# Dilated attention, state-space scan, GLU and product-key experts, with cached decoding

A Trainium2 kernel in raw Bass, and a series of changes to it. Each change is traced through the code, then its result is given.

The sync queue loads weights and caches into reused slots of `W`, `R` and `E`, while each compute engine runs its own program and only counted semaphores order them. The tensor engine projects 576 tokens to q, k, v and u through four PSUM banks, then interleaves 32 attention units with 16 chunks of a state-space scan; the vector engine adds biases and scans, and the scalar engine does exponentials and copies. A second phase attends over eight cached sequences, with cache blocks streaming through three slots, and runs the GLU in banks 6 and 7 between those steps. The last phase projects the mixed result, normalises it, picks experts by product keys and streams their rows through a ring of eight slots.

## The inputs

The reference program's inputs, by name, type and shape:

~~~text
x_prompt: float32 [1, 512, 1024]
x_sample: float32 [8, 8, 1024]
cache_k: float32 [1, 8, 2048, 8, 64]
cache_v: float32 [1, 8, 2048, 8, 64]
state_ssm_re: float32 [1, 8, 32, 64]
state_ssm_im: float32 [1, 8, 32, 64]
p_prompt: float32 [1, 1, 512, 256]
p_sample: float32 [1, 8, 8, 256]
w_in: float32 [1, 1024, 2048]
b_in: float32 [1, 2048]
lam_re: float32 [1, 32, 64]
lam_im: float32 [1, 32, 64]
log_dt: float32 [1, 32]
ssm_b_re: float32 [1, 32, 64, 16]
ssm_b_im: float32 [1, 32, 64, 16]
ssm_c_re: float32 [1, 32, 16, 64]
ssm_c_im: float32 [1, 32, 16, 64]
ssm_d: float32 [1, 32, 16]
w_glu: float32 [1, 512, 512]
b_glu: float32 [1, 512]
g_att_out: float32 [1, 512]
g_ssm_out: float32 [1, 512]
w_out: float32 [1, 1024, 1024]
b_out: float32 [1, 1024]
ln1_g: float32 [1, 1024]
ln1_b: float32 [1, 1024]
w_pq: float32 [1, 1024, 2048]
sub_keys1: float32 [1, 128, 128]
sub_keys2: float32 [1, 128, 128]
peer_u: float32 [1, 16384, 1024]
peer_v: float32 [1, 16384, 1024]
w_ple: float32 [1, 256, 1024]
w_ple_gate: float32 [1, 1024, 1024]
ln2_g: float32 [1, 1024]
ln2_b: float32 [1, 1024]
~~~

## The kernel

This version passes the check below. Parts that the changes do not touch are left out, as marked.

~~~python
from contextlib import ExitStack
import numpy as np
import concourse.bass as bass
from concourse import mybir
F32 = mybir.dt.float32
U32 = mybir.dt.uint32
ALU = mybir.AluOpType
ACT = mybir.ActivationFunctionType
AX = mybir.AxisListType
P = 128
D = 1024
DC = D // P
AW = 512
CT = AW // P
NH, HD = 8, 64
SEQ, NB, NT = 512, 8, 8
ST = NB * NT
TOK = SEQ + ST
QB = SEQ // P
BLOCKS = QB + 1
PAST = 2048
BRANCHES = ((128, 1), (512, 4), (2048, 16))
NG, GC, NS = 32, 16, 64
SJ = NG * NS // P
COLD = (PAST - 512) // 2
NK = COLD + 512
KT = NK // P
SK = NK + ST
PLE = 256
PH, PK = 8, 16
EXP = PH * PK
NKEY = 128
ALPHA = 2.0 ** 0.25
EPS = 1e-5
RING = 8
HALF = RING // 2
PAIR = 2
STEPS = QB * EXP + EXP // 2
TWO_PI = 2.0 * np.pi
TP_HI = 6.28125
TP_LO = TWO_PI - TP_HI
WIDE = TOK // 2
ROUND = 1.5 * 2.0 ** 23
NEG = -3.0e38
def column(i, at, n):
    return slice(i * RING + at, i * RING + at + n) if isinstance(i, int) else bass.ds(i * RING + at, n)
def block_of(half_turn):
    return half_turn * HALF // EXP
def turns(engine, h0, h1, half_turn):
    if h0 % 2 and h0 < h1:
        half_turn(h0 // 2, 1)
        h0 += 1
# ... lines 53 to 59 left out
def tokens_of(b):
    return b * P, (P if b < QB else ST)
def k_turn(b):
    return 2 * b - (b > 0)
def v_turn(b):
    return 2 * b + 2 - (b == NB - 1)
CACHE_TURNS = sorted([("k", b) for b in range(NB)] + [("v", b) for b in range(NB)],
                     key=lambda x: k_turn(x[1]) if x[0] == "k" else v_turn(x[1]))
PART_SLOT = [3, 0, 1, 2]
OUT_BANK = [0, 4, 4, 0, 4]
GLU_BEFORE = {NB - 3: 0, NB - 2: 2}
GLU_AFTER = {NB - 3: 1, NB - 2: 3}
SSM_OUT_AT = NB - 4
# ... lines 73 to 77 left out
    def experts(halves):
        nonlocal turn
        end = turn + halves
        while turn < end:
            upto = min(end, (turn // block + 1) * block)
            order.append(("experts", turn, upto))
            turn = upto
# ... lines 85 to 119 left out
ORDER = order_of_work()
def build(nc, A):
    ctx = ExitStack()
    with ctx:
        def sb(name, shape, dt=F32):
            return ctx.enter_context(nc.sbuf_tensor(name, shape, dt))
        def sem(name):
            return ctx.enter_context(nc.semaphore(name))
        W = sb("W", [P, 4, 4096])
        R = sb("R", [P, 16384])
        E = sb("E", [P, 19456])
        Wf = W[:, :, :].rearrange("p a b -> p (a b)")
        def view(base, at, *dims):
            n = int(np.prod(dims))
            v = base[:, at:at + n]
            if len(dims) == 2:
                v = v.rearrange("p (a b) -> p a b", a=dims[0])
            if len(dims) == 3:
                v = v.rearrange("p (a b c) -> p a b c", a=dims[0], b=dims[1])
            return v
# ... lines 140 to 192 left out
        keysT = view(E, 19040, 2, NKEY)
        pbias = view(R, 0, NH, SEQ)
        tc = view(R, 5120, SJ, P)
        ts = view(R, 7168, SJ, P)
        tm = view(R, 9216, SJ, P)
        wt = [view(R, 11264 + 1024 * i, 1024) for i in range(4)]
        rr = [view(R, 11264 + 512 * i, 4, P) for i in range(6)]
        hh = [[view(R, 14336 + 1024 * n + 512 * c, 4, P) for c in range(2)] for n in range(2)]
        vrow = view(R, 4096, AW)
        poolt1 = view(R, 15360, SJ, ST)
        kcS = [view(R, 5120 * n, CT, NK) for n in range(3)]
        vcS = [view(R, 5120 * n, KT, AW) for n in range(3)]
        rows1 = view(R, 5120 * (v_turn(NB - 1) % 3), 3, D)
        wout = [view(R, 5120 * (k_turn(NB - 1) % 3), DC, 512), view(R, 5120 * (v_turn(NB - 2) % 3), DC, 512)]
        ring = [view(R, 2 * D * ((r + 2) % RING), 2 * D) for r in range(RING)]
        pbuf = view(Wf, 0, 2, SK)
        ptS = view(Wf, 2688, 2, KT * ST + ST)
        atok = view(Wf, 4096, 2, AW)
        qblk = view(Wf, 5120, NB, CT, ST)
        sbias = view(Wf, 7168, NK + NB * ST)
        xs = [view(Wf, 8960 + 1024 * i, SJ, ST) for i in range(2)]
# ... lines 214 to 226 left out
        bank = ctx.enter_context(nc.psum_tensor("bank", [P, 8, 512], F32))
# ... lines 228 to 255 left out
        ss_full, ss_biased, sp_exp, sp_ready, sp_turned, spt_ready, so_full, so_used = (
            sem(n) for n in ("ss_full", "ss_biased", "sp_exp", "sp_ready", "sp_turned", "spt_ready", "so_full", "so_used"))
        z_ready, glu_full, sig_ready, mixed, sq_full, ssq_ready, rms_root, rms_ready = (
            sem(n) for n in ("z_ready", "glu_full", "sig_ready", "mixed", "sq_full", "ssq_ready", "rms_root", "rms_ready"))
        out_full, out_used, var_ready, ln_root, h_ready = (
            sem(n) for n in ("out_full", "out_used", "var_ready", "ln_root", "h_ready"))
        ht_full, ht_ready, gate_full, gate_sig, gate_used = (
            sem(n) for n in ("ht_full", "ht_ready", "gate_full", "gate_sig", "gate_used"))
        alpha_set, asc_ready = sem("alpha_set"), sem("asc_ready")
        pq_full, pq_ready, s_full, s_ready, s_used = (
            sem(n) for n in ("pq_full", "pq_ready", "s_full", "s_ready", "s_used"))
        gx_ready, gexp_done, picked, packed = (sem(n) for n in ("gx_ready", "gexp_done", "picked", "packed"))
        hdup = sem("hdup")
        staged, granted, slot_free, dotted, gelued, weighed, diagonal = (
            sem(n) for n in ("staged", "granted", "slot_free", "dotted", "gelued", "weighed", "diagonal"))
# ... lines 271 to 273 left out
        PROJ = ([("q", c) for c in range(CT)] + [("k", c) for c in range(CT)]
                + [("v", b) for b in range(BLOCKS)] + [("u", c) for c in range(CT)])
        UNITS = [(qb, h) for qb in range(QB) for h in range(NH)]
        block = ctx.enter_context(nc.Block())
        @block.sync
        def _(sp):
            def load(dst, src, s):
                sp.dma_start(dst, src).then_inc(s, 16)
            def columns(w, c0, c1):
                return w.rearrange("p (c n) -> p c n", c=DC)[:, :, c0:c1]
# ... lines 284 to 301 left out
            for b in range(BLOCKS):
                t0, n = tokens_of(b)
                sp.dma_start(A["v_out"][t0:t0 + n, :], vS[0:n, b, :]).then_inc(kv_left, 16)
            sp.wait_ge(k_done, CT)
            sp.dma_start(A["k_out"], kT).then_inc(kv_left, 16)
            sp.wait_ge(proj_full, len(PROJ))
            load(sbias[0:ST], A["sbias"], in_sb)
            sp.wait_ge(sc_biased, len(UNITS))
            for n, (kind, b) in enumerate(CACHE_TURNS):
                if n == 1:
                    sp.wait_ge(y_used, 4 * QB)
                if n >= 3:
                    what, b0 = CACHE_TURNS[n - 3]
                    sp.wait_ge(ss_full if what == "k" else so_full, b0 + 1)
                if kind == "k":
                    load(kcS[n % 3], A["kc"][b][:, :, 0:NK], in_cache[n % 3])
                else:
                    load(vcS[n % 3], A["vc"][b][:, 0:KT, :], in_cache[n % 3])
                if n == 5:
                    sp.wait_ge(sbu_full, 2)
                    load(glu, A["glu"], in_glu)
            sp.wait_ge(glu_full, CT)
            load(W[:, 3, :], A["w_pq"][0], in_pq[0])
            sp.wait_ge(ss_full, NB)
            load(wout[0], A["w_out"][0].rearrange("p (c n) -> p c n", c=DC), in_out[0])
            sp.wait_ge(so_full, NB - 1)
            load(wout[1], A["w_out"][1].rearrange("p (c n) -> p c n", c=DC), in_out[1])
            sp.wait_ge(kv_left, 16 * (BLOCKS + 1))
            sp.wait_ge(qblk_set, 1)
            sp.wait_ge(sy_used, 1)
            for b in range(BLOCKS):
                t0, n = tokens_of(b)
                load(hS[0:n, b, :], A["x_rows"][t0:t0 + n, :], in_xr)
            load(keysT, A["keysT"], in_keys)
            sp.wait_ge(so_full, NB)
            load(rows1, A["rows1"], in_rows1)
            load(W[:, 0, :], A["w_pq"][1], in_pq[1])
            sp.wait_ge(so_turned, NB)
            load(W[:, 1, :], A["w_pq"][2], in_pq[2])
            sp.wait_ge(sq_full, 1)
            load(W[:, 2, :], A["w_pq"][3], in_pq[3])
            sp.wait_ge(out_full, BLOCKS)
            load(rows2, A["rows2"], in_rows2)
            sp.wait_ge(hs_ready, 4 * QB + 1)
            sp.dma_start(A["stp_out"], sm[:, 14:16, :]).then_inc(outs, 16)
            for c in range(2):
                sp.dma_start(A["sts_out"][:, c], xs_last[c]).then_inc(outs, 16)
            sp.wait_ge(h_ready, BLOCKS)
            sp.dma_start(hS[ST:P, QB, :], hS[0:ST, QB, :]).then_inc(hdup, 16)
            sp.wait_ge(picked, 4 * BLOCKS)
            c0 = QB * EXP
# ... lines 353 to 366 left out
        def _(pool):
            n_link = [0]
            def link(ins):
                n_link[0] += 1
                ins.then_inc(pool_chain, 1)
                pool.wait_ge(pool_chain, n_link[0])
            nc.gpsimd.memset(ones[:, :], 1.0).then_inc(ones_set, 1)
            pool.wait_ge(proj_full, len(PROJ))
            nc.gpsimd.memset(qblk.rearrange("p a b c -> p (a b c)"), 0.0).then_inc(qblk_zero, 1)
            def wide(k, n):
                return sm[:, k, :].unsqueeze(2).broadcast_to([P, SJ, n])
            pool.wait_ge(at_done, QB)
            nc.gpsimd.memset(oS, 0.0).then_inc(os_zero, 1)
            pool.wait_ge(tables_done, 1)
# ... lines 381 to 417 left out
        def _(pe):
            mm = nc.tensor.matmul
            pe.wait_ge(in_x, 16)
            def wait_used(n):
                kind, c = PROJ[n]
                pe.wait_ge({"q": q_done, "k": k_done, "v": v_done, "u": u_done}[kind], c + 1)
            for n, (kind, c) in enumerate(PROJ):
                part = "qkvu".index(kind)
                if n == 0:
                    pe.wait_ge(in_w_first, 16)
                elif n == 1:
                    pe.wait_ge(in_w[0], 16)
                elif c == 0:
                    pe.wait_ge(in_w[part], 16)
                if n >= 2:
                    wait_used(n - 2)
                a = bank[:, 2 * (n % 2), :]
                w = W[:, PART_SLOT[part], :].rearrange("p (c n) -> p c n", c=DC)
                if kind == "v":
                    t0, m = tokens_of(c)
                    for k in range(DC):
                        last = mm(a[0:m], xT[:, k, t0:t0 + m], w[:, k, :], start=(k == 0), stop=(k == DC - 1))
                else:
                    for x in range(2):
                        for k in range(DC):
                            last = mm(bank[:, 2 * (n % 2) + x, 0:WIDE], w[:, k, c * P:c * P + P],
                                      xT[:, k, x * WIDE:(x + 1) * WIDE], start=(k == 0), stop=(k == DC - 1))
                last.then_inc(proj_full, 1)
            def scores(i):
                qb, h = UNITS[i]
                p0, c = 64 * (h % 2), h // 2
                if i >= 2:
                    pe.wait_ge(sc_biased, i - 1)
                mm(bank[:, i % 2, 0:P * (qb + 1)], qT[p0:p0 + 64, c, qb * P:qb * P + P],
                   kT[p0:p0 + 64, c, 0:P * (qb + 1)], start=True, stop=True).then_inc(sc_full, 1)
            def turn_probs(i):
                qb, _ = UNITS[i]
                pe.wait_ge(p_ready, i + 1)
                if i >= 2:
                    pe.wait_ge(pt_ready, i - 1)
                for k in range(qb + 1):
                    last = nc.tensor.transpose(bank[:, 2 + i % 2, k * P:k * P + P],
                                               pbuf[:, i % 2, k * P:k * P + P], ident[:, :])
                last.then_inc(p_turned, 1)
            def values(i):
                qb, h = UNITS[i]
                pe.wait_ge(pt_ready, i + 1)
                if i >= 1:
                    pe.wait_ge(o_normed, i)
                o = bank[:, 4, 0:HD]
                for k in range(qb + 1):
                    last = mm(o, ptS[:, i % 2, k * P:k * P + P], vS[:, k, h * HD:h * HD + HD],
                              start=(k == 0), stop=(k == qb))
                last.then_inc(o_full, 1)
            def turn_att(qb):
                pe.wait_ge(o_normed, NH * (qb + 1))
                pe.wait_ge(y_used, 4 * (qb + 1))
                for c in range(CT):
                    last = nc.tensor.transpose(bank[:, 5, c * P:c * P + P],
                                               atok[:, qb % 2, c * P:c * P + P], ident[:, :])
                last.then_inc(at_full, 1)
            def ssm_in(n):
                b, q = divmod(n, 4)
                if n >= 1:
                    pe.wait_ge(bu_used, n)
                for x in range(2):
                    for j in range(4):
                        last = mm(bank[:, 6 + x, j * P:j * P + P], Bt[:, 4 * q + j, x, :],
                                  uT[:, q, b * P:b * P + P], start=True, stop=True)
                last.then_inc(bu_full, 1)
            def ssm_out(n):
                q = n % 4
                pe.wait_ge(hs_ready, n + 1)
                if n >= 1:
                    pe.wait_ge(y_used, n)
                if n >= 4 and n % 4 == 0:
                    pe.wait_ge(at_done, n // 4)
                for j in range(4):
                    for x in range(2):
                        last = mm(bank[32 * j:32 * j + 32, 5, 0:P], Csc[:, 4 * q + j, x, :],
                                  hh[n % 2][x][:, j, :], start=(x == 0), stop=(x == 1),
                                  skip_group_check=True)
                last.then_inc(y_full, 1)
            pe.wait_ge(q_done, CT)
            pe.wait_ge(k_done, CT)
            pe.wait_ge(v_done, BLOCKS)
            pe.wait_ge(u_done, CT)
            pe.wait_ge(in_const, 16 * 3)
            pe.wait_ge(in_Bt, 16)
            scores(0)
            ssm_in(0)
            for i in range(len(UNITS) + 2):
                if i + 1 < len(UNITS):
                    scores(i + 1)
                if i % 2 == 1 and i // 2 + 1 < 4 * QB:
                    ssm_in(i // 2 + 1)
                if i < len(UNITS):
                    turn_probs(i)
                if 1 <= i <= len(UNITS):
                    values(i - 1)
                if i % 2 == 0 and 1 <= i // 2 <= 4 * QB:
                    ssm_out(i // 2 - 1)
                if i >= 2 and (i - 1) % NH == 0:
                    turn_att((i - 1) // NH - 1)
            def s_ssm_in(x):
                if x == 0:
                    pe.wait_ge(y_used, 4 * QB)
                else:
                    pe.wait_ge(sbu_used, 1)
                for j in range(SJ):
                    last = mm(bankf[:, 6 * 512 + j * ST:6 * 512 + (j + 1) * ST], Bt[:, j, x, :],
                              uT[:, j // 4, SEQ:TOK], start=True, stop=True)
                last.then_inc(sbu_full, 1)
# ... lines 531 to 571 left out
            def s_turn_out(b):
                pe.wait_ge(so_copied, b + 1)
                nc.tensor.transpose(bank[:, 5, P:2 * P], oS, ident[:, :]).then_inc(so_turned, 1)
            def s_ssm_out():
                pe.wait_ge(sx_ready, 1)
                pe.wait_ge(sbu_used, 2)
                for j in range(SJ):
                    p0 = 32 * (j % 4)
                    for x in range(2):
                        last = mm(bank[p0:p0 + 32, 6, (j // 4) * ST:(j // 4 + 1) * ST], Craw[:, j, x, :],
                                  xs[x][:, j, :], start=(x == 0), stop=(x == 1), skip_group_check=True)
                last.then_inc(sy_full, 1)
            def glu_tile(c):
                if c == 0:
                    pe.wait_ge(in_glu, 16)
                    pe.wait_ge(z_ready, 1)
                else:
                    pe.wait_ge(sig_ready, c)
                for x in range(2):
                    for k in range(CT):
                        last = mm(bank[:, 6 + x, 0:WIDE], glu[:, k, c * P:c * P + P],
                                  zT[:, k, x * WIDE:(x + 1) * WIDE], start=(k == 0), stop=(k == CT - 1))
                last.then_inc(glu_full, 1)
            s_ssm_in(0)
            pe.wait_ge(qblk_set, 1)
            pe.wait_ge(sc_biased, len(UNITS))
            pe.wait_ge(pt_ready, len(UNITS))
            s_scores(0)
            s_ssm_in(1)
# ... lines 601 to 643 left out
            def gate_turn(b):
                if b == 0:
                    pe.wait_ge(in_gate, 16 * 4)
                else:
                    pe.wait_ge(gate_used, 2 * b)
                turn_h(b, BLOCKS + b)
            def gate(b, half):
# ... lines 651 to 659 left out
                last.then_inc(gate_full, 1)
            def turn(b):
                turn_h(b, b)
            def ask(b, c):
# ... lines 664 to 667 left out
                if b == 0:
                    pe.wait_ge(in_pq[c], 16)
                if n >= 2:
                    pe.wait_ge(pq_ready, n - 1)
# ... lines 672 to 687 left out
            def experts(h0, h1):
# ... lines 689 to 705 left out
                turns(pe, h0, h1, half_turn)
            pe.wait_ge(at_done, QB)
            project(0)
            pe.wait_ge(so_used, NB)
# ... lines 710 to 743 left out
        def _(act):
            f = nc.scalar.activation
            n_link = [0]
            def link(ins):
                n_link[0] += 1
                ins.then_inc(act_chain, 1)
                act.wait_ge(act_chain, n_link[0])
# ... lines 751 to 755 left out
            f(sm[:, 7:9, :], sm[:, 5:7, :], ACT.Sin).then_inc(trig_done, 1)
            act.wait_ge(in_cols, 16)
            for n, (kind, c) in enumerate(PROJ):
                if kind in "ku":
                    act.wait_ge(proj_full, n + 1)
                    dst, col = (kT, 4 + c) if kind == "k" else (uT, 8 + c)
                    f(dst[:, c, :].rearrange("p (x t) -> p x t", x=2), bank[:, 2 * (n % 2):2 * (n % 2) + 2, 0:WIDE],
                      ACT.Identity, bias=cols[:, col:col + 1]).then_inc(k_done if kind == "k" else u_done, 1)
            act.wait_ge(q_done, CT)
            act.wait_ge(qblk_zero, 1)
            for c in range(CT):
                for e in range(2):
                    last = nc.scalar.copy(
                        qblk[64 * e:64 * e + 64, :, c, (2 * c + e) * NT:(2 * c + e + 1) * NT],
                        qT[64 * e:64 * e + 64, c, SEQ:TOK].rearrange("p (b t) -> p b t", t=NT))
            last.then_inc(qblk_set, 1)
            def exps(i):
                qb, _ = UNITS[i]
                n = P * (qb + 1)
                act.wait_ge(sc_biased, i + 1)
                f(pbuf[:, i % 2, 0:n], pbuf[:, i % 2, 0:n], ACT.Exp, bias=small[:, i % 2:i % 2 + 1],
                  accum_out=small[:, 4 + i % 4:5 + i % 4]).then_inc(p_ready, 1)
            def copy_pt(i):
                qb, _ = UNITS[i]
                n = P * (qb + 1)
                act.wait_ge(p_turned, i + 1)
                if i >= 2:
                    act.wait_ge(o_full, i - 1)
                nc.scalar.copy(ptS[:, i % 2, 0:n], bank[:, 2 + i % 2, 0:n]).then_inc(pt_ready, 1)
            def norm_out(i):
                qb, h = UNITS[i]
                act.wait_ge(o_full, i + 1)
                act.wait_ge(inverted, i + 1)
                if h == 0 and qb >= 2:
                    act.wait_ge(at_done, qb - 1)
                f(atok[:, qb % 2, h * HD:h * HD + HD], bank[:, 4, 0:HD], ACT.Copy,
                  scale=small[:, 12 + i % 4:13 + i % 4]).then_inc(o_normed, 1)
            def att_out(qb):
                act.wait_ge(o_normed, NH * (qb + 1))
                link(f(asc.rearrange("p a b -> p (a b)"), atok[:, qb % 2, 0:CT * ST], ACT.Square,
                       accum_out=small[:, 8 + 2 * (qb % 2):9 + 2 * (qb % 2)]))
                f(asc.rearrange("p a b -> p (a b)"), atok[:, qb % 2, CT * ST:AW], ACT.Square,
                  accum_out=small[:, 9 + 2 * (qb % 2):10 + 2 * (qb % 2)])
                act.wait_ge(at_full, qb + 1)
                for c in range(CT):
                    last = f(mixT[:, c, qb * P:qb * P + P], bank[:, 5, c * P:c * P + P], ACT.Copy,
                             scale=cols[:, 16 + c:17 + c])
                last.then_inc(at_done, 1)
            for i in range(len(UNITS) + 2):
                if i < len(UNITS):
                    exps(i)
                if i >= 2:
                    norm_out(i - 2)
                if 1 <= i <= len(UNITS):
                    copy_pt(i - 1)
                if i >= 2 and (i - 1) % NH == 0:
                    att_out((i - 1) // NH - 1)
            act.wait_ge(o_full, len(UNITS))
            for x in range(2):
                act.wait_ge(sbu_full, x + 1)
                nc.scalar.copy(xs[x].rearrange("p a b -> p (a b)"), bankf[:, 6 * 512:8 * 512]).then_inc(sbu_used, 1)
            def s_exp(b):
                act.wait_ge(ss_biased, b + 1)
                f(pbuf[0:ST, b % 2, :], pbuf[0:ST, b % 2, :], ACT.Exp, bias=small[0:ST, b % 2:b % 2 + 1],
                  accum_out=small[0:ST, 4 + b % 2:5 + b % 2]).then_inc(sp_exp, 1)
            def s_copy(b):
                act.wait_ge(sp_turned, b + 1)
                if b >= 2:
                    act.wait_ge(so_full, b - 1)
                nc.scalar.copy(ptS[:, b % 2, 0:KT * ST], bankf[:, 3 * 512:3 * 512 + KT * ST])
                nc.scalar.copy(ptS[0:ST, b % 2, KT * ST:(KT + 1) * ST],
                               bankf[0:ST, 3 * 512 + KT * ST:3 * 512 + (KT + 1) * ST]).then_inc(spt_ready, 1)
            def s_copy_out(b):
                act.wait_ge(so_full, b + 1)
                if b == 0:
                    act.wait_ge(os_zero, 1)
                else:
                    act.wait_ge(so_turned, b)
                for c in range(CT):
                    last = nc.scalar.copy(oS[32 * c:32 * c + 16], bank[32 * c:32 * c + 16, 5, 0:P])
                last.then_inc(so_copied, 1)
            def z_gelu():
                act.wait_ge(sy_used, 1)
                z = zT.rearrange("p a b -> p (a b)")
                f(z, z, ACT.Gelu_apprx_tanh).then_inc(z_ready, 1)
            def glu_gate(c):
                act.wait_ge(glu_full, c + 1)
                if c >= 2:
                    act.wait_ge(mixed, c - 1)
                f(sg[c % 2].rearrange("p (x t) -> p x t", x=2), bank[:, 6:8, 0:WIDE], ACT.Sigmoid,
                  bias=cols[:, 12 + c:13 + c]).then_inc(sig_ready, 1)
            s_exp(0)
            for b in range(NB):
                if b >= 1:
                    s_copy_out(b - 1)
                s_copy(b)
                if b - 1 in GLU_AFTER:
                    glu_gate(GLU_AFTER[b - 1])
                if b + 1 < NB:
# ... lines 855 to 869 left out
            def gate_turn(b):
                copy_ht(b, BLOCKS + b)
            def gate_out(b, half):
                _, m = tokens_of(b)
                act.wait_ge(gate_full, 2 * b + half + 1)
                if 2 * b + half >= 1:
                    act.wait_ge(gate_used, 2 * b + half)
                f(sgm[0:m], bank[0:m, 2 - 2 * half, :], ACT.Sigmoid).then_inc(gate_sig, 1)
            def turn(b):
                copy_ht(b, b)
            def ask_out(b, c):
                _, m = tokens_of(b)
                n = 4 * b + c
                act.wait_ge(pq_full, n + 1)
                if n >= 2:
                    act.wait_ge(s_full, n - 1)
                src = bank[:, (2, 0)[c % 2], :].rearrange("p (a t) -> p a t", t=P)
                dst = qpT[:, c % 2, :].rearrange("p (a t) -> p a t", t=P)
                nc.scalar.copy(dst[:, :, 0:m], src[:, :, 0:m]).then_inc(pq_ready, 1)
            def match_out(b, c):
                _, m = tokens_of(b)
                n = 4 * b + c
                act.wait_ge(s_full, n + 1)
                if n >= 2:
                    act.wait_ge(s_used, n - 1)
                nc.scalar.copy(sS[0:m, c % 2, :, :].rearrange("p a b -> p (a b)"),
                               bank[0:m, (3, 1)[c % 2], :]).then_inc(s_ready, 1)
            def cross(b, c):
                _, m = tokens_of(b)
                act.wait_ge(gx_ready, 4 * b + c + 1)
                f(gx[0:m], gx[0:m], ACT.Exp).then_inc(gexp_done, 1)
            def copy_stage(half, at):
                return nc.scalar.copy(stage[:, half, :], eall[:, at])
# ... lines 903 to 929 left out
            def ln_roots(b):
                act.wait_ge(var_ready, b + 1)
                f(rstd[:, b:b + 1], rstd[:, b:b + 1], ACT.Sqrt).then_inc(ln_root, 1)
            act.wait_ge(ssq_ready, 1)
            f(ssq[:, :, :], ssq[:, :, :], ACT.Sqrt).then_inc(rms_root, 1)
            ln_roots(0)
            ln_roots(1)
            turn(0)
            ask_out(0, 0)
            match_out(0, 0)
            cross(0, 0)
            act.wait_ge(picked, 1)
            for half in range(2):
                copy_stage(half, slice(half * HALF, half * HALF + HALF)).then_inc(staged, 1)
# ... lines 944 to 947 left out
            def finish(b):
                act.wait_ge(y_var, b + 1)
                f(lnrow[:, 2:3], lnrow[:, 1:2], ACT.Sqrt).then_inc(y_root, 1)
# ... lines 951 to 956 left out
        def _(dve):
# ... lines 958 to 961 left out
            def link(ins):
                n_link[0] += 1
                ins.then_inc(dve_chain, 1)
                dve.wait_ge(dve_chain, n_link[0])
            def mark(ins):
                n_link[0] += 1
                ins.then_inc(dve_chain, 1)
                return n_link[0]
            def after(n):
                dve.wait_ge(dve_chain, n)
            dve.wait_ge(in_lam, 16)
# ... lines 973 to 980 left out
            link(stt(th, kk, -float(TP_LO), th, ALU.mult, ALU.add))
            tsc(th, th, -3.1415925, 3.1415925, ALU.max, ALU.min).then_inc(trig_arg, 1)
            dve.wait_ge(trig_done, 1)
            dve.wait_ge(exp_done, 2)
# ... lines 985 to 995 left out
            tt(sm[:, 10, :], sm[:, 10, :], sm[:, 18, :], ALU.add)
            link(tt(sm[:, 11, :], sm[:, 11, :], sm[:, 19, :], ALU.subtract))
            tt(sm[:, 10, :], sm[:, 10, :], sm[:, 12, :], ALU.mult)
            link(tt(sm[:, 11, :], sm[:, 11, :], sm[:, 12, :], ALU.mult))
            def wide(k, n):
                return sm[:, k, :].unsqueeze(2).broadcast_to([P, SJ, n])
            def q_done_job(c):
                n = PROJ.index(("q", c))
                dve.wait_ge(proj_full, n + 1)
                tsc(qT[:, c, :].rearrange("p (x t) -> p x t", x=2), bank[:, 2 * (n % 2):2 * (n % 2) + 2, 0:WIDE],
                    cols[:, c:c + 1], HD ** -0.5, ALU.add, ALU.mult).then_inc(q_done, 1)
            dve.wait_ge(in_cols, 16)
            for c in range(CT):
                q_done_job(c)
            dve.wait_ge(in_ssm, 16 * 2)
            c4 = [w[:, 0:512].rearrange("p (a b) -> p a b", b=32) for w in wt]
            tt(c4[0], Craw[:, :, 0, :], wide(10, 32), ALU.mult)
            tt(c4[1], Craw[:, :, 1, :], wide(11, 32), ALU.mult)
            tt(c4[2], Craw[:, :, 0, :], wide(11, 32), ALU.mult)
            link(tt(c4[3], Craw[:, :, 1, :], wide(10, 32), ALU.mult))
            tt(Csc[:, :, 0, :], c4[0], c4[1], ALU.subtract)
            link(tt(c4[2], c4[2], c4[3], ALU.add))
            tsc(Csc[:, :, 1, :], c4[2], -1.0, None, ALU.mult)
# ... lines 1019 to 1025 left out
            def v_done_job(b):
                _, m = tokens_of(b)
                n = PROJ.index(("v", b))
                dve.wait_ge(proj_full, n + 1)
                tt(vS[0:m, b, :], bank[0:m, 2 * (n % 2), :], vrow[0:m], ALU.add).then_inc(v_done, 1)
# ... lines 1031 to 1051 left out
            def add_bias(i):
                qb, h = UNITS[i]
                m = P * (qb + 1)
                dve.wait_ge(sc_full, i + 1)
                if i >= 2:
                    dve.wait_ge(p_turned, i - 1)
                link(nc.vector.tensor_tensor_reduce(
                    pbuf[:, i % 2, 0:m], bank[:, i % 2, 0:m], pbias[:, h, SEQ - m:SEQ], 1.0, NEG,
                    ALU.add, ALU.max, small[:, 2 + i % 2:3 + i % 2]))
                tsc(small[:, i % 2:i % 2 + 1], small[:, 2 + i % 2:3 + i % 2], -1.0, None, ALU.mult).then_inc(sc_biased, 1)
            def invert(i):
                dve.wait_ge(p_ready, i + 1)
                nc.vector.reciprocal(small[:, 12 + i % 4:13 + i % 4], small[:, 4 + i % 4:5 + i % 4]).then_inc(
                    inverted, 1)
            def keep_squares(qb):
                dve.wait_ge(at_done, qb + 1)
                tt(ssq[:, 0, qb:qb + 1], small[:, 8 + 2 * (qb % 2):9 + 2 * (qb % 2)],
                   small[:, 9 + 2 * (qb % 2):10 + 2 * (qb % 2)], ALU.add)
            def flat(x):
                return x.rearrange("p a b -> p (a b)")
            def scan(n):
                b, q = divmod(n, 4)
                j = slice(4 * q, 4 * q + 4)
                c_, s_ = tc[:, j, :], ts[:, j, :]
                re = bank[:, 6, :].rearrange("p (a t) -> p a t", t=P)
                im = bank[:, 7, :].rearrange("p (a t) -> p a t", t=P)
                r_re, r_im, t1, t2, t3, t4 = rr
                h_re, h_im = hh[n % 2]
                dve.wait_ge(bu_full, n + 1)
                tt(t1, re, c_, ALU.mult)
                m12 = mark(tt(t2, im, s_, ALU.mult))
                tt(t3, im, c_, ALU.mult)
                tt(t4, re, s_, ALU.mult).then_inc(bu_used, 1)
                after(m12)
                m_re = mark(tt(r_re, t1, t2, ALU.add))
                dve.wait_ge(bu_used, n + 1)
                m_im = mark(tt(r_im, t3, t4, ALU.subtract))
                if b > 0:
                    after(m_re)
                    m_re = mark(tt(r_re[:, :, 0], r_re[:, :, 0], sm[:, 16, j], ALU.add))
                    after(m_im)
                    m_im = mark(tt(r_im[:, :, 0], r_im[:, :, 0], sm[:, 17, j], ALU.add))
                m = flat(tm[:, j, :])
                after(m_re)
                m_re = mark(nc.vector.tensor_tensor_scan(flat(t1), m, flat(r_re), 0.0, ALU.mult, ALU.add))
                after(m_im)
                m_im = mark(nc.vector.tensor_tensor_scan(flat(t2), m, flat(r_im), 0.0, ALU.mult, ALU.add))
                after(m_re)
                tt(r_re, t1, c_, ALU.mult)
                after(m_im)
                m_re = mark(tt(t3, t2, s_, ALU.mult))
                tt(r_im, t1, s_, ALU.mult)
                m_im = mark(tt(t4, t2, c_, ALU.mult))
                if n >= 2:
                    dve.wait_ge(y_full, n - 1)
                after(m_re)
                tt(h_re, r_re, t3, ALU.subtract)
                after(m_im)
                tt(h_im, r_im, t4, ALU.add).then_inc(hs_ready, 1)
            def carry(n):
                b, q = divmod(n, 4)
                j = slice(4 * q, 4 * q + 4)
                h_re, h_im = hh[n % 2]
                dve.wait_ge(hs_ready, n + 1)
                k = 0 if b < QB - 1 else 10
                o = 16 if b < QB - 1 else 14
                hl, hi = h_re[:, :, P - 1], h_im[:, :, P - 1]
                tt(sm[:, 18, j], hl, sm[:, k, j], ALU.mult)
                tt(sm[:, 19, j], hi, sm[:, k + 1, j], ALU.mult)
                tt(sm[:, 12, j], hl, sm[:, k + 1, j], ALU.mult)
                link(tt(sm[:, 13, j], hi, sm[:, k, j], ALU.mult))
                tt(sm[:, o, j], sm[:, 18, j], sm[:, 19, j], ALU.subtract)
                mark(tt(sm[:, o + 1, j], sm[:, 12, j], sm[:, 13, j], ALU.add))
            def skip_term(n):
                b, q = divmod(n, 4)
                dve.wait_ge(y_full, n + 1)
                stt(zT[:, q, b * P:b * P + P], uT[:, q, b * P:b * P + P], cols[:, 24 + q:25 + q],
                    bank[:, 5, 0:P], ALU.mult, ALU.add).then_inc(y_used, 1)
            dve.wait_ge(in_pb, 16)
            dve.wait_ge(u_done, CT)
            for i in range(len(UNITS) + 2):
                if i < len(UNITS):
                    add_bias(i)
                if 1 <= i <= len(UNITS):
                    invert(i - 1)
                if i % 2 == 0 and i // 2 < 4 * QB:
                    scan(i // 2)
                if i % 2 == 1 and i // 2 < 4 * QB:
                    carry(i // 2)
                if i % 2 == 1 and i // 2 >= 1:
                    skip_term(i // 2 - 1)
                if i >= 4 and (i - 3) % NH == 0:
                    keep_squares((i - 3) // NH - 1)
            keep_squares(QB - 1)
            nc.vector.tensor_copy(sm[:, 9, :], sm[:, 0, :]).then_inc(hs_ready, 1)
            def s_bias(b):
                dve.wait_ge(ss_full, b + 1)
# ... lines 1149 to 1156 left out
                link(tt(small[0:ST, 8:9], small[0:ST, 8:9], small[0:ST, 9:10], ALU.max))
                tsc(small[0:ST, b % 2:b % 2 + 1], small[0:ST, 8:9], -1.0, None, ALU.mult).then_inc(ss_biased, 1)
            def s_norm(b):
                dve.wait_ge(sp_exp, b + 1)
                link(nc.vector.reciprocal(small[0:ST, 12:13], small[0:ST, 4 + b % 2:5 + b % 2]))
                tsc(pbuf[0:ST, b % 2, :], pbuf[0:ST, b % 2, :], small[0:ST, 12:13], None, ALU.mult).then_inc(sp_ready, 1)
            def s_out(b):
                dve.wait_ge(so_turned, b + 1)
# ... lines 1165 to 1170 left out
            def s_skip_term():
                dve.wait_ge(sy_full, 1)
                for q in range(CT):
                    last = stt(zT[:, q, SEQ:TOK], uT[:, q, SEQ:TOK], cols[:, 24 + q:25 + q],
                               bank[:, 6, q * ST:(q + 1) * ST], ALU.mult, ALU.add)
                last.then_inc(sy_used, 1)
            def glu_product(c):
                dve.wait_ge(sig_ready, c + 1)
                link(tt(sg[c % 2], sg[c % 2], zT[:, c, :], ALU.mult))
                tt(sq[:, c, :], sg[c % 2], sg[c % 2], ALU.mult)
                tsc(mixT[:, CT + c, :], sg[c % 2], cols[:, 20 + c:21 + c], None, ALU.mult).then_inc(mixed, 1)
            dve.wait_ge(in_sb, 16)
            s_bias(0)
# ... lines 1184 to 1197 left out
            dve.wait_ge(so_used, NB)
            tt(asc, mixT[:, 0:CT, SEQ:TOK], mixT[:, 0:CT, SEQ:TOK], ALU.mult).then_inc(asc_ready, 1)
            dve.wait_ge(asc_ready, 1)
            for c in range(CT):
# ... lines 1202 to 1206 left out
            link(nc.vector.tensor_copy(ssq[0:ST, 0, QB:BLOCKS], bank[0:ST, 7, 8:9]))
            tsc(ssq[:, :, :], ssq[:, :, :], 1.0 / AW, EPS, ALU.mult, ALU.add).then_inc(ssq_ready, 1)
            dve.wait_ge(rms_root, 1)
            link(nc.vector.reciprocal(ssq[:, :, :], ssq[:, :, :]))
            def best16(v, i, x, m):
                link(nc.vector.max(v[:, 0:8], x))
                nc.vector.max_index(i[:, 0:8], v[:, 0:8], x)
                link(nc.vector.match_replace(sw[0:m, 0:x.shape[1]], v[:, 0:8], x, NEG))
                link(nc.vector.max(v[:, 8:16], sw[0:m, 0:x.shape[1]]))
                return nc.vector.max_index(i[:, 8:16], v[:, 8:16], sw[0:m, 0:x.shape[1]])
# ... lines 1217 to 1227 left out
            def cross(b, c):
                _, m = tokens_of(b)
                n = 4 * b + c
                dve.wait_ge(s_used, n + 1)
                for e in range(2):
                    a = tv[0:m, 2 * e, :].unsqueeze(2).broadcast_to([m, PK, PK])
                    d = tv[0:m, 2 * e + 1, :].unsqueeze(1).broadcast_to([m, PK, PK])
                    link(tt(cand[0:m, e, :].rearrange("p (a b) -> p a b", b=PK), a, d, ALU.add))
                    link(best16(sc[0:m, e, :], ci[0:m, e, :], cand[0:m, e, :], m))
                tt(gx[0:m], sc[0:m], sc[0:m, :, 0:1].broadcast_to([m, 2, PK]), ALU.subtract).then_inc(gx_ready, 1)
            def resolve(b, c):
                _, m = tokens_of(b)
# ... lines 1240 to 1267 left out
            def residual(b):
# ... lines 1269 to 1279 left out
                link(nc.vector.bn_aggr(mv[0:m, b, :], stats[0:m, :]))
                tsc(rstd[:, b:b + 1], mv[:, b, 1:2], EPS, None, ALU.add).then_inc(var_ready, 1)
            def normal(b):
                _, m = tokens_of(b)
                dve.wait_ge(ln_root, b + 1)
                link(nc.vector.reciprocal(rstd[0:m, b:b + 1], rstd[0:m, b:b + 1]))
                link(tsc(hS[0:m, b, :], hS[0:m, b, :], mv[0:m, b, 0:1], rstd[0:m, b:b + 1], ALU.subtract, ALU.mult))
                link(tt(hS[0:m, b, :], hS[0:m, b, :], rows1[0:m, 1, :], ALU.mult))
                tt(hS[0:m, b, :], hS[0:m, b, :], rows1[0:m, 2, :], ALU.add).then_inc(h_ready, 1)
# ... lines 1289 to 1291 left out
            for b in range(BLOCKS):
                residual(b)
                normal(b)
                if b == 1:
# ... lines 1296 to 1298 left out
                    resolve(0, 0)
            tsc(alpha_id, ident[:, :], ALPHA, None, ALU.mult).then_inc(alpha_set, 1)
            def experts(h0, h1):
                b = block_of(h0)
# ... lines 1303 to 1314 left out
            def gate_out(b, half):
                _, m = tokens_of(b)
                dve.wait_ge(gate_sig, 2 * b + half + 1)
                tt(gp[0:m, b % 4, half * 512:half * 512 + 512], sgm[0:m], bank[0:m, 3 - 2 * half, :],
                   ALU.mult).then_inc(gate_used, 1)
            def sum_of(b):
                _, m = tokens_of(b)
                dve.wait_ge(slot_free, RING + (EXP * (b + 1) if b < QB else STEPS))
                return bankf[0:m, (4 + 2 * (b % 2)) * 512:(6 + 2 * (b % 2)) * 512]
            def put_by(b):
                nc.vector.tensor_copy(keep, sum_of(b)).then_inc(acc_used, 1)
                dve.wait_ge(acc_used, b + 1)
            def finish(b):
# ... lines 1328 to 1339 left out
                link(nc.vector.bn_aggr(lnrow[0:m, 0:2], stats[0:m, :]))
                tsc(lnrow[:, 1:2], lnrow[:, 1:2], EPS, None, ALU.add).then_inc(y_var, 1)
                dve.wait_ge(y_root, b + 1)
                link(nc.vector.reciprocal(lnrow[:, 3:4], lnrow[:, 2:3]))
# ... lines 1344 to 1352 left out
def multiplicity(d):
    return sum(((d >= 0) & (d <= w) & (d % s == 0)).astype(np.float64) for w, s in BRANCHES)
def bias_of(d, slope):
    m = multiplicity(d)
    return np.where(m > 0, -slope * d + np.log(np.maximum(m, 1)), -1.0e30).astype(np.float32)
def tiles(w, parts):
    k, n = w.shape
    return np.ascontiguousarray(w.reshape(k // P, P, parts, n // parts).transpose(2, 1, 0, 3).reshape(parts, P, -1))
def by_channel(v):
    return v.reshape(-1, P).T
def spread(v):
    return np.broadcast_to(v, (P,) + v.shape)
def cache_order():
    r = np.arange(PAST)
    old = r < PAST - 512
    return np.concatenate([r[old & (r % 16 < NT)], r[~old], r[old & (r % 16 >= NT)]])
def layouts(i):
# ... lines 1370 to 1388 left out
    def states(v):
        return v.reshape(SJ, P).T
# ... lines 1391 to 1423 left out
    a["fold"] = np.tile(np.eye(ST, dtype=np.float32), (2, 1))
    a["iota"] = spread(np.arange(PK, dtype=np.float32))
    return {k: np.ascontiguousarray(v) for k, v in a.items()}
def kernel(**inputs):
# ... lines 1428 to 1431 left out
    A = {n: nc.dram_tensor("d_" + n, v.shape, mybir.dt.from_np(v.dtype), kind="ExternalInput").ap() for n, v in arrays.items()}
    made = {"y": (TOK, D), "k_out": (P, CT, TOK), "v_out": (TOK, AW), "stp_out": (P, 2, SJ), "sts_out": (P, 2, SJ, NB)}
    for n, shape in made.items():
        A[n] = nc.dram_tensor("d_" + n, shape, F32, kind="ExternalOutput").ap()
# ... lines 1436 to 1448 left out
~~~

## The check

Each version is built for the chip and then run in the instruction-level simulator with its race detector on. The run must end, and the outputs must be finite and agree with the reference within bounds. A version can fail by a data race (a PSUM bank conflict among them), a semaphore race, a deadlock, NaN or inf, wrong values, a read of memory that it has not written, or a refusal by the build. The simulator fills memory that was never written with NaN and refuses most reads of bytes that still belong to an earlier tile.

## Change 1, to the kernel above

~~~diff
--- before.py
+++ after.py
@@ -1002,8 +1002,9 @@
             def q_done_job(c):
                 n = PROJ.index(("q", c))
                 dve.wait_ge(proj_full, n + 1)
-                tsc(qT[:, c, :].rearrange("p (x t) -> p x t", x=2), bank[:, 2 * (n % 2):2 * (n % 2) + 2, 0:WIDE],
-                    cols[:, c:c + 1], HD ** -0.5, ALU.add, ALU.mult).then_inc(q_done, 1)
+                tsc(qT[:, c, 0:SEQ], bank[:, 2 * (n % 2), :], cols[:, c:c + 1], HD ** -0.5, ALU.add, ALU.mult)
+                tsc(qT[:, c, SEQ:TOK], bank[:, 2 * (n % 2) + 1, 0:ST], cols[:, c:c + 1], HD ** -0.5,
+                    ALU.add, ALU.mult).then_inc(q_done, 1)
             dve.wait_ge(in_cols, 16)
             for c in range(CT):
                 q_done_job(c)
~~~

`q_done_job` now fills `qT` with two operations, one reading all 512 columns of the first bank and one reading `ST` columns of the next. Two things are to be checked: whether `q_done` rises only after both reads of the banks that later projections reuse, and whether the columns read are those the projection matmuls write, for the same tokens.

The first operation has no increment; the second carries `.then_inc(q_done, 1)`. Both run on the vector engine, whose queue is strict FIFO, so `q_done` rises behind both reads. `wait_used(n - 2)` then holds the projection that reuses the two banks, and this order is sound.

The projection of a `q` tile writes `bank[:, 2 * (n % 2) + x, 0:WIDE]` for `x` in 0 and 1, with `WIDE` = 576 // 2 = 288. For `n` = 0, the first entry of `PROJ`, that is columns 0 to 287 of bank 0 for tokens 0 to 287 and columns 0 to 287 of bank 1 for tokens 288 to 575. `q_done_job(0)` now reads `bank[:, 2 * (n % 2), :]`, all 512 columns of bank 0. Columns 288 to 511, 224 of them, have no write yet, since the `v` projections that fill all 512 columns come later in `PROJ`, so this first read already takes in unwritten PSUM.

The second operation would also store tokens 288 to 351 as 512 to 575, but it comes later. A chip is harmed too: by the Trainium skill's PSUM page, a kernel starts with whatever data the previous one left there.

Verdict: it reads memory that it has not written, or goes out of bounds.

Result: the version read memory that it had not written, or went out of bounds.

~~~text
RuntimeError: Attempt to read data for psum tensor bank (id: 1) accessed memory that's partially uninitialized
~~~

## Change 2, to the kernel above

~~~diff
--- before.py
+++ after.py
@@ -801,17 +801,17 @@
                     last = f(mixT[:, c, qb * P:qb * P + P], bank[:, 5, c * P:c * P + P], ACT.Copy,
                              scale=cols[:, 16 + c:17 + c])
                 last.then_inc(at_done, 1)
-            for i in range(len(UNITS) + 2):
+            for i in range(len(UNITS) + 3):
                 if i < len(UNITS):
                     exps(i)
-                if i >= 2:
+                if 2 <= i < len(UNITS) + 2:
                     norm_out(i - 2)
                 if 1 <= i <= len(UNITS):
                     copy_pt(i - 1)
-                if i >= 2 and (i - 1) % NH == 0:
-                    att_out((i - 1) // NH - 1)
+                if i > 2 and (i - 2) % NH == 0:
+                    att_out((i - 2) // NH - 1)
             act.wait_ge(o_full, len(UNITS))
-            for x in range(2):
+            def copy_ssm_in(x):
                 act.wait_ge(sbu_full, x + 1)
                 nc.scalar.copy(xs[x].rearrange("p a b -> p (a b)"), bankf[:, 6 * 512:8 * 512]).then_inc(sbu_used, 1)
             def s_exp(b):
@@ -844,7 +844,9 @@
                     act.wait_ge(mixed, c - 1)
                 f(sg[c % 2].rearrange("p (x t) -> p x t", x=2), bank[:, 6:8, 0:WIDE], ACT.Sigmoid,
                   bias=cols[:, 12 + c:13 + c]).then_inc(sig_ready, 1)
+            copy_ssm_in(0)
             s_exp(0)
+            copy_ssm_in(1)
             for b in range(NB):
                 if b >= 1:
                     s_copy_out(b - 1)
~~~

On the scalar engine `att_out` runs one loop iteration later, and the two copies into `xs` are placed before and after `s_exp(0)`. Two things are to be checked: whether `at_done` still rises early enough for the waits in `norm_out`, `ssm_out` and `keep_squares`, and whether `s_exp(0)` can finish without the second increment of `sbu_used`.

`att_out(qb)` moves from loop index 8qb + 9 to 8qb + 10, and a range of 34 + 1 keeps index 34 for `qb` = 3. `norm_out(16)` and `norm_out(24)`, at 18 and 26, want `at_done` 1 and 2, raised by the same queue at 10 and 18. `ssm_out(4)`, at tensor index 10, wants `at_done` 1. Before `att_out(0)` the scalar queue runs `exps(10)`, `norm_out(8)` and `copy_pt(9)`; they and `at_full` 1 need `scores(10)`, `values(8)`, `turn_probs(9)` and `turn_att(0)`, all issued by tensor index 9, and `add_bias(10)`. `ssm_out(8)` and `ssm_out(12)` repeat this 8 and 16 indices later. `keep_squares(qb)` waits at vector index 8qb + 11 or after the loop, behind the `add_bias` that `att_out` needs.

`s_exp(0)` waits for `ss_biased` 1, which follows `ss_full` 1 from `s_scores(0)`. The tensor engine issues `s_scores(0)` before `s_ssm_in(1)`, and the latter wants `sbu_used` 1, given by `copy_ssm_in(0)` ahead of `s_exp(0)`. No step up to `s_exp(0)` needs the second increment, and `copy_ssm_in(1)` then finds `sbu_full` reaching 2.

Verdict: it passes the check.

Result: the version passed the check.

## Change 3, to the kernel above

~~~diff
--- before.py
+++ after.py
@@ -317,7 +317,7 @@
                     load(kcS[n % 3], A["kc"][b][:, :, 0:NK], in_cache[n % 3])
                 else:
                     load(vcS[n % 3], A["vc"][b][:, 0:KT, :], in_cache[n % 3])
-                if n == 5:
+                if n == 2:
                     sp.wait_ge(sbu_full, 2)
                     load(glu, A["glu"], in_glu)
             sp.wait_ge(glu_full, CT)
~~~

The load of `glu`, with its wait on `sbu_full`, moves from the sixth turn of the cache loop to the third. Two things are to be checked: whether `s_ssm_in(1)` can raise `sbu_full` to 2 with only the first three cache loads issued, and whether the bytes of `glu` have no remaining reader or writer once that wait passes.

By the end of `n` = 2 the turns k0, k1 and v0 are issued. `s_ssm_in(0)` waits for `y_used` 16 and raises `sbu_full` to 1; the scalar engine copies `xs[0]` and raises `sbu_used` to 1. The tensor engine then runs `s_scores(0)`, on k0 from turn 0, and directly after it `s_ssm_in(1)`, which wants only `sbu_used` 1. So `sbu_full` reaches 2 without turns 3 to 15.

The move skips three waits: `ss_full` 1, `ss_full` 2 and `so_full` 1. By the Trainium skill's page on TensorE, matmuls complete in program order, so `sbu_full` 2 already implies `ss_full` 1. The other two cover score and value steps repeated up to b = 7. `GLU_AFTER` puts tiles 1 and 3 at 5 and 6, so `glu` holds weights among those steps and their buffers lie elsewhere. The copy of `xs[1]` may still run, but `s_ssm_out` reads `xs` behind `sx_ready`, which the sixth turn did not await either, so `xs` cannot share those bytes. The wait on `sbu_full` 2, after the last read of `Bt`, stays on the load.

Verdict: it passes the check.

Result: the version passed the check.
